# A change to a kernel

A Trainium2 kernel in Tile. Each change is traced through the code before it is run; then its result is given, and at the end why.

## The inputs

From the reference program:

~~~python
D_MODEL = 1024
BATCH = 1
SEQ = 256
DEPTH = 2
N_BRANCH = 4
HEAD_DIM = 64
BRANCH_WIDTH = D_MODEL // N_BRANCH
N_HEADS = BRANCH_WIDTH // HEAD_DIM
NORM_EPS = 1e-6
RW_DECAY_LORA = 64
RW_AAA_LORA = 64
RW_GATE_LORA = 128
RW_DECAY_SCALE = 0.606531
RW_LN_EPS = 64e-5
SB_BLOCK = 128
RET_CHUNK = 128
RET_GN_EPS = 1e-5
ROPE_BASE = 10000.0
CONV_WIDTH = 31
CONV_LN_EPS = 1e-5
D_FF = 2816
N_EXPERTS = 8
TOP_K = 2
D_FF_EXPERT = 1408
MOE_BLOCK = 256
RW_IN = 3 * BRANCH_WIDTH + RW_DECAY_LORA + RW_AAA_LORA + RW_GATE_LORA
SB_IN = 3 * BRANCH_WIDTH
RET_IN = 4 * BRANCH_WIDTH
CONV_IN = 2 * BRANCH_WIDTH
N_IN = RW_IN + SB_IN + RET_IN + CONV_IN
MIX_SPLITS = [RW_IN, RW_IN + SB_IN, RW_IN + SB_IN + RET_IN]
RW_SPLITS = [BRANCH_WIDTH, 2 * BRANCH_WIDTH, 3 * BRANCH_WIDTH,
             3 * BRANCH_WIDTH + RW_DECAY_LORA, 3 * BRANCH_WIDTH + RW_DECAY_LORA + RW_AAA_LORA]
N_A_LAYERS = DEPTH // 2
N_B_LAYERS = DEPTH - N_A_LAYERS
LRU_WIDTH = D_MODEL
LRU_HEADS = 8
def setup_inputs(seed=0):
    out = dict(first_inputs(seed))
    for name, value in second_inputs(seed + 1).items():
        if name != "x":
            out[name + "_2"] = value
    return out
def setup_inputs(seed=0):
    import zlib
    import numpy as np
    out = dict(_drawn_inputs(seed))
    spreads = {}
    factors = {'rw_k_k': 3.069,
     'rw_ln_b': 8.0,
     'conv_b': 4.878,
     'conv_ln_b': 8.0,
     'a_norm_2': 5.052,
     'a_gate_b_2': 8.0,
     'kv_norm_2': 8.0,
     'k_norm_2': 8.0,
     'cmp_pos_2': 28.139,
     'cmp_b1_2': 51.428,
     'cmp_b2_2': 37.368,
     'b_norm_2': 8.0,
     'b_gate_b_2': 64.0,
     'q_norm_2': 8.0,
     'f_norm_2': 3.169}
    for name, (base, spread) in spreads.items():
        noise = np.random.default_rng([zlib.crc32(name.encode()), seed]).standard_normal(out[name].shape)
        drawn = base * np.exp(spread * noise) if base else spread * noise
        out[name] = __import__('jax').numpy.asarray(drawn.astype(out[name].dtype))
    for name, factor in factors.items():
        out[name] = (out[name] * factor).astype(out[name].dtype)
    return out
~~~

## The kernel

This version passes the check below. Parts that the changes do not touch are left out, as marked.

~~~python
from contextlib import ExitStack, nullcontext
import numpy as np
import concourse.bass as bass
import concourse.tile as tile
from concourse import mybir
F32 = mybir.dt.float32
F32R = mybir.dt.float32r
BF16 = mybir.dt.bfloat16
I32 = mybir.dt.int32
U8 = mybir.dt.uint8
AF = mybir.ActivationFunctionType
ALU = mybir.AluOpType
AX = mybir.AxisListType
PSUM = bass.MemoryType.PSUM
RAW, NHL, SUB, MORE = 3, 3, 1024, 6
OFF = 2000
DEEP = dict(mix0=1, mix1=1)
HOW = dict(rec="00000000001010100")
SB = 4
P = 128
S = 256
D = 1024
KD = D // P
H = 4
HD = 64
C = 256
RWS = 0.606531
EPS = 1e-6
def _chunk_fm(w, cols, kgroups):
    out = []
    k = w.shape[0] // P
    wk = w.reshape(k, P, w.shape[1])
    for c in cols:
        k0 = 0
        for kg in kgroups:
            piece = wk[k0:k0 + kg][:, :, c]
            out.append(np.ascontiguousarray(piece.transpose(1, 0, 2)).reshape(P, -1))
            k0 += kg
    return out
QC = [np.arange(0, 512), np.concatenate([np.arange(512, 768), np.arange(1024, 1072)]), np.arange(768, 1024)]
def _cols(n, c):
    return [np.arange(i, min(i + c, n)) for i in range(0, n, c)]
class Pack:
    def __init__(self):
        self.parts, self.at, self.n = [], {}, 0
    def add(self, name, a):
        a = np.asarray(a, np.float32)
        self.at[name] = (self.n, a.shape[1])
        self.parts.append(a)
        self.n += a.shape[1]
    def col(self, name, v):
        v = np.asarray(v)
        self.add(name, v.reshape(-1, P).T)
    def row(self, name, v):
        v = np.asarray(v).reshape(1, -1)
        self.add(name, np.broadcast_to(v, (P, v.shape[1])))
    def array(self):
        return np.ascontiguousarray(np.concatenate(self.parts, axis=1))
def _pad_rows(w, top, total=P):
    out = np.zeros((total, w.shape[1]), np.float32)
    out[top:top + w.shape[0]] = w
    return out
# ... lines 63 to 88 left out
def masks():
    i = np.arange(P)
    c = {}
    c["sb"] = (i[:, None] < i[None, :]) & (i[:, None] // 32 == i[None, :] // 32)
    for lev in range(5):
        r, q = (i[:, None] % 32) >> lev, i[None, :32] >> lev
        c[f"mu{lev}"] = (q % 2 == 1) & (r == q - 1)
    return c
# ... lines 97 to 100 left out
    def tab(pos):
        ang = pos.astype(np.float32)[:, None] * fr[None, :]
        co, si = np.cos(ang), np.sin(ang)
        return np.concatenate([co, co], axis=1), np.concatenate([-si, si], axis=1)
# ... lines 105 to 119 left out
def mix_cols():
    rw = np.arange(1024)
    sb = 1024 + np.arange(768)
    ret = 1792 + np.arange(1024)
    cv = 2816 + np.arange(512)
    fm = [rw[:512], rw[512:], cv, ret[:512], ret[768:]]
    tm = [sb[:512], np.concatenate([sb[512:], ret[512:768]])]
    return fm, tm
def layout(inp, phases):
# ... lines 129 to 133 left out
    for l in range(2):
# ... lines 135 to 142 left out
        v.col("sbq", np.tile(g["sb_q_norm"][l], 2))
        v.col("sbk", np.tile(g["sb_k_norm"][l], 2))
# ... lines 145 to 220 left out
        pc = []
# ... lines 222 to 233 left out
class Prog:
    def __init__(self, ctx, tc, a, at, first):
        self.tc, self.nc, self.a, self.at = tc, tc.nc, a, at
        nc = self.nc
        self.cpool = ctx.enter_context(tc.tile_pool(name="cpool", bufs=1))
        self.ring = ctx.enter_context(tc.tile_pool(name="ring", bufs=1))
        self.act = ctx.enter_context(tc.tile_pool(name="act", bufs=1))
        self.pp = None
        self.ps = ctx.enter_context(tc.tile_pool(name="ps", bufs=1, space=PSUM))
        self.n = 0
        self.x = self.cpool.tile([P, KD, S], F32, name="x")
# ... lines 245 to 247 left out
        raw = self.ring.tile([P, 2048], F32, name=self.nm("raw"), tag="raw", bufs=RAW)
# ... lines 249 to 255 left out
        self.vec = self.cpool.tile([P, a["vec"].shape[1]], F32, name="vec")
        nc.scalar.dma_start(self.vec, a["vec"])
        self.cst = self.cpool.tile([P, a["cst"].shape[1]], F32, name="cst")
        self.msk = self.cpool.tile([P, a["msk"].shape[1]], U8, name="msk")
        self.pvec = None
        nc.sync.dma_start(self.cst[:, 0:2 * P], a["cst"][:, 0:2 * P])
        self.eps = {}
        for e in (1e-6, 1e-5, 64e-5):
            t = self.cpool.tile([P, 1], F32, name=f"eps{len(self.eps)}")
            nc.gpsimd.memset(t, e)
            self.eps[e] = t
        warm = self.cpool.tile([P, 1], F32, name="warm")
        nc.scalar.copy(warm, self.eps[1e-6])
    def keep_busy(self, n):
        o, any_ = self.bank("mx"), self.eps[1e-6].bitcast(BF16)[:, 0:1]
        for i in range(n):
            self.nc.tensor.matmul(o[:, :S], any_.to_broadcast([P, P]), any_.to_broadcast([P, S]), start=True, stop=True)
    def late(self):
        nc, a = self.nc, self.a
        if self.have_late:
            return
        self.have_late = True
        nc.sync.dma_start(self.cst[:, 2 * P:], a["cst"][:, 2 * P:])
        n = a["msk"].shape[1] // 2
        for i in range(2):
            m32 = self.ring.tile([P, 2048], F32, name=self.nm("raw"), tag="raw", bufs=RAW)
            nc.sync.dma_start(m32[:, 0:n], a["msk"][:, n * i:n * i + n])
            nc.gpsimd.tensor_copy(self.msk[:, n * i:n * i + n], m32[:, 0:n])
    def c(self, name):
        o, n = self.at["cst"][name]
        return self.cst[:, o:o + n]
    def v(self, name, j=None):
        vec, at = (self.vec, self.at["vec"]) if name in self.at["vec"] else self.pvec
        o, n = at[name]
        return vec[:, o:o + n] if j is None else vec[:, o + j:o + j + 1]
    def phase_vec(self, ap, at):
        t = self.t([ap.shape[1]], "pvec", 1)
        (self.nc.gpsimd if self.have_late else self.nc.sync).dma_start(t, ap)
        self.pvec = (t, self.at[at])
    def m(self, name):
        o, n = self.at["msk"][name]
        return self.msk[:, o:o + n]
    def nm(self, s):
        self.n += 1
        return f"{s}_{self.n}"
    def dbg(self, name, ap):
        if name in self.a:
            self.nc.sync.dma_start(self.a[name], ap)
    def bank(self, tag="lin"):
        return self.ps.tile([P, 512], F32, name=self.nm(tag), tag=tag, bufs=4)
    def t(self, shape, tag, bufs=2, dt=F32):
        return self.pp.tile([P] + list(shape), dt, name=self.nm(tag), tag=tag, bufs=bufs)
    def g(self, shape, tag, bufs=1, dt=F32):
        return self.act.tile([P] + list(shape), dt, name=self.nm(tag), tag=tag, bufs=bufs)
    def phase(self, name):
        prog = self
        class Phase:
            def __enter__(self):
                self.cm = prog.tc.tile_pool(name=prog.nm(name), bufs=1, reuse_waits="tile")
                prog.pp = self.cm.__enter__()
            def __exit__(self, *e):
                self.cm.__exit__(*e)
                prog.pp = None
        return Phase()
    def prefetch(self, w):
        for i in range(RAW):
            raw = self.ring.tile([P, 2048], F32, name=self.nm("raw"), tag="raw", bufs=RAW)
            self.nc.sync.dma_start(raw, w[i])
            self.ahead.append(raw)
    def piece(self, ap, k, n, lazy=False):
        nc = self.nc
        m = k * n
        raw = self.ahead.pop(0) if self.ahead and not self.own else None
        if raw is None:
            if not self.own and self.pieces % (RAW + self.more) < RAW:
                raw = self.ring.tile([P, 2048], F32, name=self.nm("raw"), tag="raw", bufs=RAW)
# ... lines 332 to 339 left out
        def part(k0):
            kc = min(per, k - k0)
            if self.parts % (NHL + self.deep) < NHL:
                hi = self.ring.tile([P, SUB], F32R, name=self.nm("whi"), tag="whi", bufs=NHL)
                lo = self.ring.tile([P, SUB], F32R, name=self.nm("wlo"), tag="wlo", bufs=NHL)
# ... lines 345 to 347 left out
            src = raw[:, k0 * n:(k0 + kc) * n]
            with self.tc.high_priority(offset=self.off):
                f = self.how.pop(0) if self.how else 0
                if first and k0 == 0:
# ... lines 352 to 417 left out
    def gained(self, d, gain, hi, lo):
        self.nc.scalar.activation(hi[:, d], self.x[:, d], AF.Copy, scale=self.v(gain, d))
        self.nc.vector.scalar_tensor_tensor(lo[:, d], self.x[:, d], self.v(gain, d), hi[:, d].bitcast(F32),
                                            op0=ALU.mult, op1=ALU.subtract)
    def squares(self, acc, gain, hi, lo, begin=None):
        nc = self.nc
        for j in range(KD // 2):
            sl = slice(2 * j, 2 * j + 2)
            if gain:
                with self.tc.high_priority(offset=2100) if j == 0 else nullcontext():
                    for d in (2 * j, 2 * j + 1):
                        self.gained(d, gain, hi, lo)
            if j == 0 and begin:
                self.begun = self.piece(*begin)
            if j == 0:
                nc.scalar.activation(acc, self.x[:, sl], AF.Square)
            else:
                sq = self.g([2, S], "nsq", 1)
                nc.scalar.activation(sq, self.x[:, sl], AF.Square)
                nc.vector.tensor_add(acc, acc, sq)
        nc.vector.tensor_add(acc[:, 0], acc[:, 0], acc[:, 1])
    def norm(self, gain, eps=EPS, want_row=True, want_col=False, begin=None):
        nc = self.nc
        if gain:
            x2 = self.x2 = self.g([KD, 2, S], "x2", 1, F32R)
            hi, lo = x2[:, :, 0], x2[:, :, 1]
        else:
            hi = lo = None
        acc = self.g([2, S], "nacc", 1)
        with self.tc.high_priority():
            self.squares(acc, gain, hi, lo, begin)
        rb = col = None
        if want_row:
            pb = self.bank("mx")
            nc.tensor.matmul(pb[:, :S], self.c("ones"), acc[:, 0], start=True, stop=True)
            rb = self.g([S], "rstd", 2)
            self.rnorm(rb, pb[:, :S], 1.0 / D, eps)
        if want_col:
            pc = self.bank("mx")
            for t in range(2):
                nc.tensor.matmul(pc[:, t:t + 1], acc[:, 0, t * P:(t + 1) * P], self.c("ones")[:, 0:1],
                                 start=True, stop=True)
            col = self.g([2], "rcol", 2)
            self.rnorm(col, pc[:, :2], 1.0 / D, eps)
        return hi, lo, rb, col
    def bc(self, ap, n, axis=1):
        return ap.unsqueeze(axis).to_broadcast([ap.shape[0], n, ap.shape[1]]) if axis == 1 else None
    def scaled(self, out, bank, rb):
        self.nc.vector.tensor_tensor(out, bank, self.bc(rb, 2), op=ALU.mult)
    def resid(self, j, bank):
        sl = slice(2 * j, 2 * j + 2)
        self.nc.vector.tensor_add(self.x[:, sl], self.x[:, sl], bank)
    def wide(self, w, first, kgroups, nf, x2, sink, tag):
        nc = self.nc
        nk = sum(kgroups)
        parts = []
        k0 = 0
        for g, kg in enumerate(kgroups):
            parts += [(k0 + a, kc, hi, lo) for a, kc, hi, lo in self.piece(w[first + g], kg, nf * P)]
# ... lines 477 to 497 left out
    def ffn(self, gain, w13, w2, between=None):
        nc = self.nc
        xhi, xlo, rb, _ = self.norm(gain)
        nff = 22
        g2 = self.t([nff, 2, S], "g2", 1, F32R)
        ghi, glo = g2[:, :, 0], g2[:, :, 1]
        tags = ("lin", "mx")
        for c in range(11):
            def sink(f, bank, c=c):
# ... lines 507 to 513 left out
                fb = self.sf
                nc.vector.tensor_tensor(fb, fb, self.bc(rb, 2), op=ALU.mult)
                if f == 1:
                    self.sa = fb
# ... lines 518 to 527 left out
            def sink(f, bank, j=j):
                for i in range(2):
                    nc.vector.tensor_add(self.x[:, 2 * j + f], self.x[:, 2 * j + f], bank[:, i])
# ... lines 531 to 536 left out
    def rows_bc(self, ap, shape):
        return ap.to_broadcast(shape)
    def transpose(self, out, in_):
        self.nc.tensor.transpose(out, in_, self.c("ident"))
    def rnorm(self, out, ps, scale, eps, shape=None):
        self.nc.scalar.activation(out, ps, AF.Sqrt, scale=scale, bias=self.eps[eps])
        self.nc.vector.reciprocal(out, out)
    def head_norm(self, y, tag, eps):
        nc = self.nc
        bufs = {"rp": 2, "s": SB}[tag]
        sq = self.t([2, S], tag, bufs)
        nc.scalar.activation(sq, y, AF.Square)
        vp = self.bank("mx").rearrange("p (f t) -> p f t", f=2)
        nc.tensor.matmul(vp, self.c("bmean"), sq, start=True, stop=True)
        rs = self.t([2, S], tag, bufs)
        self.rnorm(rs, vp, 1.0, eps)
        nc.vector.tensor_mul(y, y, rs)
    def log_exp(self):
        pin = self.tc.keep_in_program_order(self.nc.scalar.preload_act_table_set("natural_log_exp_and_others"))
        return self.tc.issue_after(pin.ins)
    def split(self, hi, lo, src):
        self.nc.scalar.copy(hi, src)
        return self.nc.vector.tensor_sub(lo, src, hi.bitcast(F32))
    def rwkv(self, l, X, y):
        nc = self.nc
        m, v, c = self.m, self.v, self.c
        T = lambda shape=(2, S), tag="rp", bufs=1, dt=F32: self.t(list(shape), tag, 2 if tag == "rp" else bufs, dt)
        CH = 2
        Xr, Xk, Xv, Xg = X
        ta = T([S], "rwta")
        nc.scalar.activation(ta[0:64], Xg[0:64, 0], AF.Tanh)
        nc.vector.tensor_copy(ta[64:128], Xg[64:128, 0])
        tg = T([S], "rwtg", 1)
        nc.scalar.activation(tg, Xg[:, 1], AF.Sigmoid)
        sw, av = T(tag="r1"), T(tag="r2")
        pbs = [self.bank("mx").rearrange("p (f t) -> p f t", f=2) for _ in range(2)]
        for f in range(2):
            for i, name in enumerate(("w2", "a2")):
                r0 = slice(i * HD, (i + 1) * HD)
                nc.tensor.matmul(pbs[i][:, f], v(name)[r0, f * P:(f + 1) * P], ta[r0], start=True, stop=True)
        for pb, dst, bias in zip(pbs, (sw, av), ("rw_w0", "rw_a0")):
            for f in range(2):
                nc.scalar.activation(dst[:, f], pb[:, f], AF.Sigmoid, bias=v(bias, f))
        cx = T([2, CH, P + 1], "r3")
        nc.gpsimd.memset(cx[:, :, :, 0:1], 0.0)
        for f in range(2):
            for ch in range(CH):
                nc.vector.tensor_tensor_scan(cx[:, f, ch, 1:], c("ones"), sw[:, f, ch * P:(ch + 1) * P], 0.0,
                                             op0=ALU.mult, op1=ALU.add)
        cm = T([2, CH, 2], "rwcm", 1)
# ... lines 587 to 590 left out
        for f in range(2):
            for ch in range(CH):
                nc.scalar.activation(ex[:, f, ch], cx[:, f, ch], AF.Exp, scale=-RWS, bias=cm[:, f, ch, 0:1])
                nc.scalar.activation(ei[:, f, ch], cx[:, f, ch, 1:], AF.Exp, scale=RWS, bias=cm[:, f, ch, 1:2])
        ecm = T([2], "rwec", 1)
        nc.scalar.activation(ecm, cm[:, :, 1, 1], AF.Exp)
        nc.vector.tensor_mul(ecm, ecm, ex[:, :, 0, P])
        sq, kk, kp = T(), T(tag="r3"), T(tag="rwkp", bufs=1)
        for f in range(2):
            nc.scalar.activation(sq[:, f], Xk[:, f], AF.Square, scale=v("rw_k_k", f))
        pb = self.bank("mx").rearrange("p (f t) -> p f t", f=2)
        nc.tensor.matmul(pb, c("bmean"), sq, start=True, stop=True)
        rn = T()
        nc.scalar.activation(rn, pb, AF.Sqrt, scale=float(HD))
        nc.vector.tensor_scalar(rn, rn, 1e-12, None, op0=ALU.max)
        nc.vector.reciprocal(rn, rn)
        omk = T([2], "rwok", 1)
        nc.vector.tensor_scalar(omk, v("rw_k_a"), -1.0, 1.0, op0=ALU.mult, op1=ALU.add)
        for f in range(2):
            nc.vector.scalar_tensor_tensor(kk[:, f], Xk[:, f], v("rw_k_k", f), rn[:, f],
                                           op0=ALU.mult, op1=ALU.mult)
            nc.vector.tensor_scalar(kp[:, f], av[:, f], v("rw_k_a", f), omk[:, f:f + 1],
                                    op0=ALU.mult, op1=ALU.add)
        nc.vector.tensor_mul(kp, kp, Xk)
        ar = T([2, 2, 2, P], "rwar", 1)
        kkc = kk.rearrange("p f (c t) -> p f c t", c=CH)
        for f in range(2):
            nc.vector.scalar_tensor_tensor(ar[:, f, :, 0], kkc[:, f], -1.0, ex[:, f, :, 0:P],
                                           op0=ALU.mult, op1=ALU.mult)
            nc.vector.tensor_mul(ar[:, f, :, 1], Xr[:, f].rearrange("p (c t) -> p c t", c=CH), ex[:, f, :, 1:])
        be, ka = T(tag="rwbe", bufs=1), T(tag="rwka", bufs=1)
# ... lines 622 to 626 left out
        pb = self.bank("mx").rearrange("p (c f d) -> p c f d", c=CH, f=2)
# ... lines 628 to 632 left out
        pb = self.bank("mx").rearrange("p (c f d) -> p c f d", c=2, f=2)
# ... lines 634 to 637 left out
        def products(src, ch):
            pbs = [self.bank("mx").rearrange("p (f i n) -> p f i n", i=2, f=2) for _ in range(2)]
            for f in range(2):
                for hf in range(2):
                    r0 = slice(hf * HD, (hf + 1) * HD)
                    nc.tensor.matmul(pbs[hf][:, f], src[r0, f, ch * P:(ch + 1) * P], ar[r0, f, ch],
                                     start=True, stop=True)
            return pbs
        tb, tb5, rv, N, x0 = [], [], [], [], []
        small = lambda tag: self.t([CH, H, 32], tag, 1)
        heads = lambda ap: ap.rearrange("p c h j -> p (c h) j")
        Np, Mp, a_ = small("rwta"), small("rwmp"), small("rwxp")
        x1 = self.t([CH, H, P], "rwx", 1)
        tri = [self.t([2, 2, H, P], tag, 1) for tag in ("rwtb", "macc")]
        nc.gpsimd.memset(x1, 0.0)
        for ch in range(CH):
# ... lines 654 to 663 left out
            for i, op in enumerate((ALU.is_gt, ALU.is_ge)):
                flat = tr[:, i].rearrange("p k h t -> p (k h) t")
                nc.gpsimd.affine_select(flat, flat, pattern=[[0, 2 * H], [1, P]], fill=0.0, base=0,
                                        channel_multiplier=-1, compare_op=op)
            x0.append(t32)
# ... lines 669 to 779 left out
        pb = self.bank("mx").rearrange("p (f t) -> p f t", f=2)
        nc.tensor.matmul(pb, c("bmean"), bo, start=True, stop=True)
        nc.vector.scalar_tensor_tensor(bo, pb, float(HD), Xv, op0=ALU.mult, op1=ALU.mult)
        nc.vector.tensor_add(y, y, bo)
        pb = self.bank("mx").rearrange("p (f t) -> p f t", f=2)
        for f in range(2):
            nc.tensor.matmul(pb[:, f], v("g2")[:, f * P:(f + 1) * P], tg, start=True, stop=True)
        nc.vector.tensor_mul(y, y, pb)
    def attend(self, at0, at1, vt, off):
# ... lines 789 to 801 left out
    def half(self, ap, hf):
        return ap.rearrange("p (f q) t -> p f q t", q=2)[:, :, hf]
    def scores(self, kz, q):
        nc = self.nc
        z = [self.bank("mx").rearrange("p (h t) -> p h t", h=2) for _ in range(2)]
        z1 = self.bank("mx").rearrange("p (h t) -> p h t", h=H)
        for f in range(2):
            for hf in range(2):
                nc.tensor.matmul(z[f][:, hf], kz[:, hf, f, 0:P], q[:, f], start=hf == 0, stop=hf == 1)
        for f in range(2):
            for hf in range(2):
                nc.tensor.matmul(z1[:, 2 * f + hf], kz[:, hf, f, P:], q[:, f, P:],
                                 start=f + hf == 0, stop=f + hf == 2)
        return z, z1
    def stick(self, l, qk, vt, y):
        nc = self.nc
        v, c = self.v, self.c
        T = lambda shape=(2, S), tag="s", bufs=SB, dt=F32: self.t(list(shape), tag, bufs, dt)
        ss = T([2, 8], "sbss", 1)
        for tb in range(2):
# ... lines 822 to 827 left out
        for tb in range(2):
# ... lines 829 to 874 left out
    def retention(self, l, pr, gt, vt, y):
        nc = self.nc
        v, c = self.v, self.c
        T = lambda shape=(2, S), tag="s", bufs=SB, dt=F32: self.t(list(shape), tag, bufs, dt)
# ... lines 879 to 896 left out
        for tb in range(2):
            nc.vector.tensor_tensor(vh[:, tb], vh[:, tb], mv[:, tb].unsqueeze(2).to_broadcast([P, H, HD]),
                                    op=ALU.subtract)
        z, z1 = self.scores(kz, q)
# ... lines 901 to 911 left out
    def conv(self, l, u, y):
        nc = self.nc
        v, c = self.v, self.c
        T = lambda shape=(2, S), tag="s", bufs=SB, dt=F32: self.t(list(shape), tag, bufs, dt)
# ... lines 916 to 927 left out
        nc.scalar.activation(sq, y, AF.Square)
        vp = self.bank("mx")
        for f in range(2):
            nc.tensor.matmul(vp[:, 0:S], c("cmean"), sq[:, f], start=f == 0, stop=f == 1)
        rs = T([S], "rwrv1", 1)
        self.rnorm(rs, vp[:, 0:S], 1.0, 1e-5)
        nc.vector.tensor_mul(y, y, self.bc(rs, 2))
        for f in range(2):
            nc.scalar.activation(y[:, f], y[:, f], AF.Silu, scale=v("conv_ln_w", f), bias=v("conv_ln_b", f))
    def mix(self, l):
        nc = self.nc
        v = self.v
        a = self.a
        T = lambda shape=(2, S), tag="s", bufs=SB, dt=F32: self.t(list(shape), tag, bufs, dt)
        xhi, xlo, rb, rc = self.norm(f"norm_mix{l}", want_col=True)
        w = a[f"Ww_in{l}"]
        if self.have_late:
# ... lines 945 to 948 left out
        X = [T(tag=t, bufs=1) for t in ("rwXr", "rwA", "rwXv", "rwB")]
        om = T([8], "rwom", 1)
        for ch in range(2):
            def sink(b, bank, ch=ch):
# ... lines 953 to 958 left out
                nc.gpsimd.memset(pt[:, :, 0:1], 0.0)
                self.scaled(pt[:, :, 1:], bank, rb)
                for f in range(2):
                    ft = 4 * ch + 2 * b + f
# ... lines 963 to 971 left out
            def sink(t, o, ch=ch):
                nc.scalar.activation((qk, vt)[ch][:, t], o, AF.Copy, scale=rc[:, t:t + 1])
# ... lines 974 to 976 left out
        def sink(b, bank):
            if b == 0:
                self.scaled(u[:, :, 30:], bank, rb)
            else:
                t = T()
                self.scaled(t, bank, rb)
                nc.scalar.activation(t, t, AF.Sigmoid)
                nc.vector.tensor_mul(u[:, :, 30:], u[:, :, 30:], t)
        self.fm(w, 8, [4, 4], 4, xhi, xlo, sink)
        pr = T([4, S], "retp", 1)
        self.fm(w, 10, [4, 4], 4, xhi, xlo, lambda b, bank: self.scaled(pr[:, 2 * b:2 * b + 2], bank, rb))
        gt = T(tag="gt", bufs=1)
        def sink(b, bank):
            self.scaled(gt, bank, rb)
            nc.scalar.activation(gt, gt, AF.Silu)
        self.fm(w, 12, [8], 2, xhi, xlo, sink)
        self.stick(l, qk, vt, br[1])
        self.retention(l, pr, gt, vt, br[2])
        self.conv(l, u, br[3])
        acc = T([KD, S], "macc", 1)
        sg = {}
        def gate(i):
            sg[i] = [acc[:, 0:4], acc[:, 4:8]] if i == 1 else [T([4, S], tag, 1) for tag in ("rwx", "rwar")]
            for ch in range(2):
                def sink(b, bank):
                    o = sg[i][ch][:, 2 * b:2 * b + 2]
                    self.scaled(o, bank, rb)
                    nc.scalar.activation(o, o, AF.Sigmoid)
                self.fm(a[f"Ww_gate{l}{i}"], 2 * ch, [4, 4], 4, xhi, xlo, sink)
        def branch(i):
# ... lines 1007 to 1009 left out
            def sink(b, bank):
                o = sg[i][b // 2][:, 2 * (b % 2):2 * (b % 2) + 2]
                sl = slice(2 * b, 2 * b + 2)
                if i == 0:
                    with self.tc.high_priority(offset=OFF):
                        nc.vector.tensor_mul(o, o, bank)
                        nc.vector.tensor_add(o, acc[:, sl], o)
                        self.split(mhi[:, sl], mlo[:, sl], o)
                    return
                nc.vector.tensor_mul(o, o, bank)
                if i != 1:
                    nc.vector.tensor_add(acc[:, sl], acc[:, sl], o)
            self.fm(a[f"Ww_branch{l}{i}"], 0, [2], 8, bhi, blo, sink, "mx", i == 0)
        for i in (1, 2, 3):
# ... lines 1024 to 1030 left out
    def moe(self, after):
        nc, c, v, a = self.nc, self.c, self.v, self.a
        T = lambda shape, tag, bufs=1, dt=F32: self.t(list(shape), tag, bufs, dt)
# ... lines 1034 to 1045 left out
        def tokens(q):
            for d in range(4 * q, 4 * q + 4):
                nc.scalar.activation(xg[:, d], self.x[:, d], AF.Copy, scale=v("norm_ffn1", d))
            out = []
            for tb in range(2):
                pt = self.bank("mx")
                for d in range(4):
                    self.transpose(pt[:, d * P:(d + 1) * P], xg[:, 4 * q + d, tb * P:(tb + 1) * P])
                out.append(pt)
            return out
        def token_split(q, pts):
            sl = slice(512 * q, 512 * (q + 1))
            for tb in range(2):
                self.split(hhi[:, tb, sl], hlo[:, tb, sl], pts[tb])
        pl = self.bank("mx").rearrange("p (t e) -> p t e", e=P)
        def logits(ks):
            for k in ks:
                for tb in range(2):
                    nc.tensor.matmul(pl[:, tb], self.x[:, k, tb * P:(tb + 1) * P], rg[:, k],
                                     start=k + tb == 0, stop=k + tb == KD)
        logits(range(KD))
        pts = [tokens(q) for q in range(2)]
        self.keep_busy(4)
        L = T([2, 8], "lg")
        nc.vector.tensor_copy(L, pl[:, 0:2, 0:8])
        gt, eq = T([2, 8, 8], "gt"), T([2, 8, 8], "eq")
        sel, cnt = T([2, 8], "sel", 1, BF16), T([2, 8], "cnt")
        lj = L.unsqueeze(2).to_broadcast([P, 2, 8, 8])
        le = L.unsqueeze(3).to_broadcast([P, 2, 8, 8])
        nc.vector.tensor_tensor(gt, lj, le, op=ALU.is_gt)
        nc.vector.tensor_tensor(eq, lj, le, op=ALU.is_equal)
        nc.vector.tensor_mul(eq, eq, v("jlte").rearrange("p (e j) -> p e j", e=8).unsqueeze(1)
                             .to_broadcast([P, 2, 8, 8]))
        nc.vector.tensor_add(gt, gt, eq)
        nc.vector.tensor_reduce(cnt, gt, axis=AX.X, op=ALU.add)
        nc.vector.tensor_scalar(sel, cnt, 2.0, None, op0=ALU.is_lt)
        pp = self.bank("mx")
        nc.tensor.matmul(pp[:, 0:16], tri, sel.rearrange("p t e -> p (t e)"), start=True, stop=False)
        nc.tensor.matmul(pp[:, 8:16], one, sel[:, 0], start=False, stop=True)
        pos = T([2, 8], "pos")
        nc.vector.scalar_tensor_tensor(pos, pp[:, 0:16].rearrange("p (t e) -> p t e", t=2), 1.0, sel,
                                       op0=ALU.add, op1=ALU.mult)
        for q in range(2):
            token_split(q, pts[q])
        gr = T([2, 8, 4], "gr", 1, F32R)
        def weights():
            _, _, _, rc = self.norm(None, want_row=False, want_col=True)
            gate, mx = T([2, 8], "gate"), T([2, 1], "mx1")
            nc.vector.tensor_reduce(mx, L, axis=AX.X, op=ALU.max)
            nc.vector.tensor_tensor(gate, L, mx.to_broadcast([P, 2, 8]), op=ALU.subtract)
            for tb in range(2):
                nc.scalar.activation(gate[:, tb], gate[:, tb], AF.Exp, scale=rc[:, tb:tb + 1])
            nc.vector.tensor_mul(gate, gate, sel)
            nc.vector.tensor_reduce(mx, gate, axis=AX.X, op=ALU.add)
            nc.vector.reciprocal(mx, mx)
            nc.vector.tensor_tensor(gate, gate, mx.to_broadcast([P, 2, 8]), op=ALU.mult)
            for i, src in enumerate((gate, rc.unsqueeze(2).to_broadcast([P, 2, 8]))):
                nc.vector.tensor_copy(gr[:, :, :, 2 * i], src)
                nc.vector.tensor_tensor(gr[:, :, :, 2 * i + 1], src, gr[:, :, :, 2 * i].bitcast(F32),
                                        op=ALU.subtract)
        mosti = T([1], "mosti", 1, I32)
        def longest():
            pcn = self.bank("mx")
            for tb in range(2):
                nc.tensor.matmul(pcn[:, 0:8], one, sel[:, tb], start=tb == 0, stop=tb == 1)
            most = T([1], "most")
            nc.vector.tensor_reduce(most, pcn[:, 0:8], axis=AX.X, op=ALU.max)
            nc.vector.tensor_copy(mosti, most)
        def experts(base):
            ps = pos
            if base:
                ps = T([2, 8], "pos2")
                nc.vector.tensor_scalar(ps, pos, float(-base), None, op0=ALU.add)
            rows = [None] * 4
            def gather(e2):
                G, GT, gs = T([2, 2, P], "G", 2, F32R), T([2, S], "GT", 2, F32R), T([2, 2], "gs", 2)
                for tb in range(2):
                    for i in range(2):
                        e = 2 * e2 + i
                        nc.vector.tensor_scalar(G[:, tb, i], v("iota"), ps[:, tb, e:e + 1], None, op0=ALU.is_equal)
                ehi, elo = T([KD, 2, P], "ehi", 2, F32R), T([KD, 2, P], "elo", 2, F32R)
                for d2 in range(4):
                    for src, dst in ((hhi, ehi), (hlo, elo)):
                        pt = self.bank("mx").rearrange("p (d n) -> p d n", d=2)
                        for i in range(2):
                            d = 2 * d2 + i
                            for tb in range(2):
                                nc.tensor.matmul(pt[:, i], src[:, tb, d * P:(d + 1) * P],
                                                 G[:, tb].rearrange("p e n -> p (e n)"), start=tb == 0, stop=tb == 1)
                        o = dst[:, 2 * d2:2 * d2 + 2].rearrange("p d e n -> p d (e n)")
                        (nc.vector.tensor_copy if e2 == 0 and src is hlo else nc.scalar.copy)(o, pt)
                rows[e2] = ehi, elo, gs, GT
                return G
            def slots(e2, G):
                ehi, elo, gs, GT = rows[e2]
                pg = self.bank("mx")[:, 0:8].rearrange("p (e n) -> p e n", e=2)
                for i in range(2):
                    for tb in range(2):
                        nc.tensor.matmul(pg[:, i], G[:, tb, i], gr[:, tb, 2 * e2 + i], start=tb == 0, stop=tb == 1)
                nc.vector.tensor_reduce(gs, pg.rearrange("p e (n h) -> p e n h", h=2), axis=AX.X, op=ALU.add)
                pt = self.bank("mx").rearrange("p (e t) -> p e t", e=2)
                for i in range(2):
                    for tb in range(2):
                        self.transpose(pt[:, i, tb * P:(tb + 1) * P], G[:, tb, i].bitcast(F32))
                nc.scalar.copy(GT, pt)
            G = gather(0)
            if not base:
                weights()
                longest()
# ... lines 1155 to 1164 left out
        reg = nc.values_load(mosti[0:1, 0:1], min_val=0, max_val=S)
        with self.tc.If(reg > P):
            experts(P)
        self.more, self.own = 0, False
    def expert(self, e, ehi, elo, gs, GT):
        nc = self.nc
        T = lambda shape, tag, bufs=1, dt=F32: self.t(list(shape), tag, bufs, dt)
        w13, w2 = self.a[f"Wm13{e}"], self.a[f"Wm2{e}"]
        ghi, glo = T([11, P], "ghi", 1, F32R), T([11, P], "glo", 1, F32R)
        rs = gs[:, 1:2]
        for ci, n in enumerate((512, 512, 384)):
            sa = T([512], "sa", 2)
            def sink_a(t, o):
                nc.scalar.activation(sa[:, :n], o, AF.Silu, scale=rs)
            def sink_b(t, o):
                nc.vector.scalar_tensor_tensor(sa[:, :n], o, rs, sa[:, :n], op0=ALU.mult, op1=ALU.mult)
                pt = self.bank("mx")
                for j in range(n // P):
                    self.transpose(pt[:, j * P:(j + 1) * P], sa[:, j * P:(j + 1) * P])
                sl = slice(4 * ci, 4 * ci + n // P)
                self.split(ghi[:, sl], glo[:, sl], pt[:, :n].rearrange("p (j s) -> p j s", s=P))
# ... lines 1186 to 1188 left out
        def scale(b, o):
            ns = slice(512 * b, 512 * (b + 1))
            nc.scalar.activation(yhi[:, ns], o, AF.Copy, scale=gs[:, 0:1])
            nc.vector.scalar_tensor_tensor(ylo[:, ns], o, gs[:, 0:1], yhi[:, ns].bitcast(F32),
                                           op0=ALU.mult, op1=ALU.subtract)
        def scatter(j):
            po = self.bank("mx").rearrange("p (d t) -> p d t", d=2)
            for i in range(2):
                ds = slice((2 * j + i) * P, (2 * j + i + 1) * P)
                nc.tensor.matmul(po[:, i], yhi[:, ds], GT, start=True, stop=False)
                nc.tensor.matmul(po[:, i], ylo[:, ds], GT, start=False, stop=True)
            self.resid(j, po)
        if e == 7:
            for b in range(2):
                def sink(t, o, b=b):
                    scale(b, o)
                    for j in (2 * b, 2 * b + 1):
                        scatter(j)
# ... lines 1207 to 1222 left out
    def rates(self):
        nc, lam = self.nc, self.v("lam")
        self.sc, self.nsc = (self.cpool.tile([P, 8], F32, name=n) for n in ("sc", "nsc"))
        u = self.t([8], "fa", 2)
        with self.log_exp():
            nc.scalar.activation(u, lam, AF.Abs)
            nc.scalar.activation(u, u, AF.Exp, scale=-1.0)
            nc.scalar.activation(u, u, AF.Ln, bias=1.0)
        nc.vector.tensor_scalar(self.sc, lam, -1.0, 0.0, op0=ALU.mult, op1=ALU.max)
        nc.vector.tensor_add(u, u, self.sc)
        nc.vector.tensor_scalar(self.sc, u, -8.0, None, op0=ALU.mult)
        nc.vector.tensor_scalar(self.nsc, u, 4.0, None, op0=ALU.mult)
    def recurrent(self):
        nc, c, v, a = self.nc, self.c, self.v, self.a
        T = lambda shape=(2, S), tag="t512", bufs=4, dt=F32: self.t(list(shape), tag, bufs, dt)
        self.keep_busy(10)
        xhi, xlo, rb, _ = self.norm("a_norm", begin=(a["Wa_in"][0], 4, 512))
        self.phase_vec(a["rvec"], "rvec")
        sc, nsc = self.sc, self.nsc
# ... lines 1242 to 1244 left out
        def conv(j, bank):
            xp = T([2, 3 + S], "xp", 2)
            nc.gpsimd.memset(xp[:, :, 0:3], 0.0)
            self.scaled(xp[:, :, 3:], bank, rb)
            x = xs[j] = T(tag=f"x{j}", bufs=1)
            for f in range(2):
                d = 2 * j + f
                nc.gpsimd.tensor_scalar(x[:, f], xp[:, f, 3:], v("cw", 24 + d), v("cb", d), op0=ALU.mult, op1=ALU.add)
                for k in range(3):
                    nc.vector.scalar_tensor_tensor(x[:, f], xp[:, f, k:k + S], v("cw", 8 * k + d), x[:, f],
                                                   op0=ALU.mult, op1=ALU.add)
        def gates(j):
# ... lines 1257 to 1259 left out
            for f in range(2):
                d = 2 * j + f
                for i in range(2):
                    o = (8 * i + d) * P
                    nc.tensor.matmul(pg[i][:, f], v("gw")[:, o:o + P], x[:, f], start=True, stop=True)
                nc.scalar.activation(als[j][:, f], pg[0][:, f], AF.Sigmoid, bias=v("gb", d))
                nc.scalar.activation(gis[j][:, f], pg[1][:, f], AF.Sigmoid, bias=v("gb", 8 + d))
                last.append(nc.scalar.activation(ths[j][:, f], als[j][:, f], AF.Tanh, scale=nsc[:, d:d + 1]))
            nc.vector.tensor_mul(gis[j], gis[j], x)
        def coefficients():
            with self.tc.issue_after(last[-1].ins):
                for j in range(4):
                    sq = nc.scalar.activation(ths[j], ths[j], AF.Sqrt)
                    if j < 2:
                        nc.vector.tensor_mul(gis[j], gis[j], ths[j])
            with self.tc.issue_after(sq.ins):
                for j in range(4):
                    for f in range(2):
                        d = 2 * j + f
                        ex = nc.scalar.activation(als[j][:, f], als[j][:, f], AF.Exp, scale=sc[:, d:d + 1])
            last.append(ex)
        def scan(j):
            if j > 1:
                nc.vector.tensor_mul(gis[j], gis[j], ths[j])
            nc.vector.scalar_tensor_tensor(ths[j], als[j], 1.0, gis[j], op0=ALU.add, op1=ALU.mult)
            for f in range(2):
                nc.vector.tensor_tensor_scan(xs[j][:, f], als[j][:, f], ths[j][:, f], 0.0, op0=ALU.mult, op1=ALU.add)
        def outs(j):
            sl = slice(2 * j, 2 * j + 2)
            with self.tc.issue_after(last[-1].ins):
                nc.scalar.activation(ys[j], ys[j], AF.Gelu_apprx_tanh)
            nc.vector.tensor_mul(ys[j], ys[j], xs[j])
            return self.split(yhi[:, sl], ylo[:, sl], ys[j])
        def sink2(j, bank):
            ys[j] = T(tag=f"y{j}", bufs=1)
            self.scaled(ys[j], bank, rb)
            if j > 1:
                with self.tc.issue_after(first[0].ins):
                    scan(j)
                    outs(j)
        W = a["Wa_in"]
# ... lines 1301 to 1305 left out
        def early():
            scan(0)
            first.append(outs(0))
            with self.tc.issue_after(first[0].ins):
                scan(1)
                outs(1)
# ... lines 1312 to 1334 left out
    def rope_tm(self, out, x, A, B):
        nc = self.nc
        n = x.shape[1]
        hd = HD // 2
        t = self.t([n, HD], "rope", 1)
        nc.vector.tensor_tensor(t[:, :, 0:hd], x[:, :, hd:], self.bc(B[:, 0:hd], n), op=ALU.mult)
        nc.vector.tensor_tensor(t[:, :, hd:], x[:, :, 0:hd], self.bc(B[:, hd:], n), op=ALU.mult)
        nc.vector.tensor_tensor(out, x, self.bc(A, n), op=ALU.mult)
        nc.vector.tensor_add(out, out, t)
    def tables(self, g, co, si, tag, n):
        nc = self.nc
        hd = HD // 2
        A, B = self.t([n, HD], tag + "A", 1), self.t([n, HD], tag + "B", 1)
        co = co.rearrange("p (n d) -> p n d", n=n)
        si = si.rearrange("p (n d) -> p n d", n=n)
        nc.vector.tensor_tensor(A, co, self.bc(g, n), op=ALU.mult)
        nc.vector.tensor_tensor(B[:, :, 0:hd], si[:, :, 0:hd], self.bc(g[:, hd:], n), op=ALU.mult)
        nc.vector.tensor_tensor(B[:, :, hd:], si[:, :, hd:], self.bc(g[:, 0:hd], n), op=ALU.mult)
        return A, B
    def nsa(self):
        nc, c, v, a = self.nc, self.c, self.v, self.a
        T = lambda shape=(2, S), tag="t512", bufs=2, dt=F32: self.t(list(shape), tag, bufs, dt)
# ... lines 1357 to 1364 left out
        nc.vector.tensor_copy(idb, c("ident"))
# ... lines 1366 to 1372 left out
        nc.gpsimd.tensor_copy(rep, c("ident").rearrange("p (g n) -> p g n", g=4).unsqueeze(2).to_broadcast([P, 4, 4, 32]))
# ... lines 1374 to 1390 left out
            def sink(t, o):
                nc.scalar.activation((kt, vt)[ch][:, t], o, AF.Copy, scale=rc[:, t:t + 1])
# ... lines 1393 to 1398 left out
        def qlin(ch):
            cols = QC[ch]
            def sink(t, o):
                n = 256 if ch else 512
                nc.scalar.copy(q[:, t, cols[0]:cols[0] + n], o[:, :n])
                if ch == 1:
                    nc.vector.scalar_tensor_tensor(gt[:, 1 - t], o[:, n:], rc[:, t:t + 1], v("gb"),
                                                   op0=ALU.mult, op1=ALU.add)
            self.tmaj(a["Wb_in"], 2 * ch, [4, 4], len(cols), bhi, blo, 2, sink)
# ... lines 1408 to 1423 left out
        def hidden(j, chi, clo):
            hid = T([S], "hid", 1)
            def sink(t, o):
                nc.vector.tensor_add(hid, o, v(f"b1{j}"))
                nc.scalar.activation(hid, hid, AF.Gelu_apprx_tanh)
            self.tmaj(a[f"Wc1{j}"], 0, [8, 8], 256, chi, clo, 1, sink)
            return hid
# ... lines 1431 to 1466 left out
        for tb in range(2):
# ... lines 1468 to 1489 left out
        def qstat(hb):
            h8 = slice(8 * hb, 8 * hb + 8)
            for tb in range(2):
                sq = T([512])
                nc.scalar.activation(sq, q[:, tb, 512 * hb:512 * hb + 512], AF.Square, scale=rc[:, tb:tb + 1])
                nc.vector.tensor_reduce(qs[:, 1 - tb, h8], sq.rearrange("p (h d) -> p h d", d=HD), axis=AX.X, op=ALU.add)
            self.rnorm(qs[:, :, h8], qs[:, :, h8], 1.0 / HD, EPS)
            for tb in range(2):
                nc.vector.tensor_scalar(qs[:, 1 - tb, h8], qs[:, 1 - tb, h8], rc[:, tb:tb + 1], HD ** -0.5,
                                        op0=ALU.mult, op1=ALU.mult)
            nc.vector.tensor_scalar(nqs[:, :, h8], qs[:, :, h8], -1.0, None, op0=ALU.mult)
        def qrope(hb):
            for tb in range(2):
                qr = qrs[tb] = T([8, HD], "qr", 2)
                self.rope_tm(qr, q[:, tb, 512 * hb:512 * hb + 512].rearrange("p (h d) -> p h d", d=HD),
                             qA[:, tb], qB[:, tb])
        qrs = {}
        def qprep(hb):
            for tb in range(2):
                qr = qrs[tb]
                pt = self.bank("mx").rearrange("p (f t) -> p f t", f=4)
                for f in range(4):
                    self.transpose(pt[:, f], qr[:, 2 * f:2 * f + 2].rearrange("p h d -> p (h d)"))
                nc.scalar.copy(qT[:, 4 * hb:4 * hb + 4, tb * P:(tb + 1) * P], pt)
# ... lines 1514 to 1641 left out
ALL = ("mix0", "ffn", "mix1", "moe", "rec", "f0", "nsa", "f1")
def kernel(**inputs):
# ... lines 1644 to 1646 left out
    arrays, at = layout(inputs, ALL)
    a = {}
    for name, x in arrays.items():
        a[name] = nc.dram_tensor(name, x.shape, mybir.dt.from_np(x.dtype), kind="ExternalInput").ap()
    a["out"] = nc.dram_tensor("out", (P, KD * S), F32, kind="ExternalOutput").ap()
# ... lines 1652 to 1657 left out
~~~

## The check

Each version is built for the chip and then run in the instruction-level simulator with its race detector on. The run must end, and the outputs must be finite and agree with the reference within bounds. A version can fail by a data race, a semaphore race, a deadlock, NaN or inf, wrong values, a read of memory that it has not written, or a refusal by the build. The simulator fills memory that was never written with NaN and refuses most reads of bytes that still belong to an earlier tile. Tile gives a tile its slot at its first write; tiles of one tag take their slots in the order in which the code first writes them, while other ready work may be reordered; a deadlock over slots is found when the kernel is built.

## Change 1, to the kernel above

~~~diff
--- before.py
+++ after.py
@@ -446,19 +446,20 @@
         acc = self.g([2, S], "nacc", 1)
         with self.tc.high_priority():
             self.squares(acc, gain, hi, lo, begin)
-        rb = col = None
+        pc = self.bank("mx")
+        for t in range(2):
+            nc.tensor.matmul(pc[:, t:t + 1], acc[:, 0, t * P:(t + 1) * P], self.c("ones")[:, 0:1],
+                             start=True, stop=True)
+        col = self.g([2], "rcol", 2)
+        self.rnorm(col, pc[:, :2], 1.0 / D, eps)
+        rb = None
         if want_row:
             pb = self.bank("mx")
-            nc.tensor.matmul(pb[:, :S], self.c("ones"), acc[:, 0], start=True, stop=True)
+            for t in range(2):
+                nc.tensor.matmul(pb[:, t * P:(t + 1) * P], col[:, t:t + 1].to_broadcast([P, P]), self.c("ident"),
+                                 start=True, stop=True)
             rb = self.g([S], "rstd", 2)
-            self.rnorm(rb, pb[:, :S], 1.0 / D, eps)
-        if want_col:
-            pc = self.bank("mx")
-            for t in range(2):
-                nc.tensor.matmul(pc[:, t:t + 1], acc[:, 0, t * P:(t + 1) * P], self.c("ones")[:, 0:1],
-                                 start=True, stop=True)
-            col = self.g([2], "rcol", 2)
-            self.rnorm(col, pc[:, :2], 1.0 / D, eps)
+            nc.scalar.copy(rb, pb[:, :S])
         return hi, lo, rb, col
     def bc(self, ap, n, axis=1):
         return ap.unsqueeze(axis).to_broadcast([ap.shape[0], n, ap.shape[1]]) if axis == 1 else None
@@ -549,8 +550,10 @@
         vp = self.bank("mx").rearrange("p (f t) -> p f t", f=2)
         nc.tensor.matmul(vp, self.c("bmean"), sq, start=True, stop=True)
         rs = self.t([2, S], tag, bufs)
-        self.rnorm(rs, vp, 1.0, eps)
-        nc.vector.tensor_mul(y, y, rs)
+        nc.scalar.activation(rs, vp, AF.Sqrt, bias=self.eps[eps])
+        for f in range(2):
+            nc.vector.reciprocal(rs[:, f], rs[:, f])
+            nc.vector.tensor_mul(y[:, f], y[:, f], rs[:, f])
     def log_exp(self):
         pin = self.tc.keep_in_program_order(self.nc.scalar.preload_act_table_set("natural_log_exp_and_others"))
         return self.tc.issue_after(pin.ins)
@@ -563,11 +566,12 @@
         T = lambda shape=(2, S), tag="rp", bufs=1, dt=F32: self.t(list(shape), tag, 2 if tag == "rp" else bufs, dt)
         CH = 2
         Xr, Xk, Xv, Xg = X
-        ta = T([S], "rwta")
-        nc.scalar.activation(ta[0:64], Xg[0:64, 0], AF.Tanh)
-        nc.vector.tensor_copy(ta[64:128], Xg[64:128, 0])
-        tg = T([S], "rwtg", 1)
-        nc.scalar.activation(tg, Xg[:, 1], AF.Sigmoid)
+        ta, tg = T([S], "rwta"), T([S], "rwtg", 1)
+        pin = self.tc.keep_in_program_order(nc.scalar.preload_act_table_set("sigmoid_and_others"))
+        with self.tc.issue_after(pin.ins):
+            nc.scalar.activation(ta[0:64], Xg[0:64, 0], AF.Tanh)
+            nc.vector.tensor_copy(ta[64:128], Xg[64:128, 0])
+            nc.scalar.activation(tg, Xg[:, 1], AF.Sigmoid)
         sw, av = T(tag="r1"), T(tag="r2")
         pbs = [self.bank("mx").rearrange("p (f t) -> p f t", f=2) for _ in range(2)]
         for f in range(2):
@@ -603,7 +607,8 @@
         rn = T()
         nc.scalar.activation(rn, pb, AF.Sqrt, scale=float(HD))
         nc.vector.tensor_scalar(rn, rn, 1e-12, None, op0=ALU.max)
-        nc.vector.reciprocal(rn, rn)
+        for f in range(2):
+            nc.vector.reciprocal(rn[:, f], rn[:, f])
         omk = T([2], "rwok", 1)
         nc.vector.tensor_scalar(omk, v("rw_k_a"), -1.0, 1.0, op0=ALU.mult, op1=ALU.add)
         for f in range(2):
@@ -1085,8 +1090,6 @@
         pos = T([2, 8], "pos")
         nc.vector.scalar_tensor_tensor(pos, pp[:, 0:16].rearrange("p (t e) -> p t e", t=2), 1.0, sel,
                                        op0=ALU.add, op1=ALU.mult)
-        for q in range(2):
-            token_split(q, pts[q])
         gr = T([2, 8, 4], "gr", 1, F32R)
         def weights():
             _, _, _, rc = self.norm(None, want_row=False, want_col=True)
@@ -1122,7 +1125,11 @@
                 for tb in range(2):
                     for i in range(2):
                         e = 2 * e2 + i
-                        nc.vector.tensor_scalar(G[:, tb, i], v("iota"), ps[:, tb, e:e + 1], None, op0=ALU.is_equal)
+                        g = nc.vector.tensor_scalar(G[:, tb, i], v("iota"), ps[:, tb, e:e + 1], None, op0=ALU.is_equal)
+                if e2 == base == 0:
+                    with self.tc.issue_after(g.ins):
+                        for q in range(2):
+                            token_split(q, pts[q])
                 ehi, elo = T([KD, 2, P], "ehi", 2, F32R), T([KD, 2, P], "elo", 2, F32R)
                 for d2 in range(4):
                     for src, dst in ((hhi, ehi), (hlo, elo)):
~~~

### Trace

1. The hunks in diff order.
- `norm`: the column statistic `col` (tag `rcol`, act pool, bufs 2, [P,2]) is now always computed through bank `pc` (tag `mx`, bufs 4). `rb` (tag `rstd`) is built from `col` by two matmuls into `pb` and a `nc.scalar.copy`.
- `head_norm`: `rnorm` inlined; reciprocal and multiply split over `f`.
- `rwkv` start: a preload of `sigmoid_and_others`, with Tanh, the copy and Sigmoid under `issue_after(pin.ins)`; tiles `ta`, `tg` unchanged.
- `rwkv`: the reciprocal of `rn` split over `f`.
- `moe`: the `token_split` loop removed after `pos`; it reads four `mx` banks `pts` and writes `hhi`, `hlo`.
- `gather`: the same loop added after the `G` writes when `e2 == base == 0`, under `issue_after(g.ins)`.

2. Values in `norm`. `pc[:, t]` = `acc[:, 0, tP:(t+1)P].T @ ones[:, 0:1]`, so `pc[p, t]` is the sum of squares of token tP+p and `col[p, t]` its reciprocal rms. Does the new pair rebuild the row form? The Trainium skill, TensorE: Matmul & The Clock Gate, states that a matmul gives `lhsT.T @ rhs`. Here `lhsT[k, m] = col[k, t]` and `rhs = ident`, so `out[m, n] = col[n, t]`. Trip t=0 fills columns 0..127 with tokens 0..127, trip t=1 columns 128..255 with tokens 128..255, on all 128 partitions. That is the old `rb`.

3. PSUM flags. Both matmuls into `pb` carry `start=True, stop=True` on disjoint columns. The second clears the bank's written-bits but leaves the data, and nothing accumulates afterwards. The copy reads `pb[:, :S]`, 256 columns, all written. `pc[:, :2]` has both columns written before `rnorm`.

4. Operands. `col[:, t:t + 1].to_broadcast([P, P])` keeps dim 0 as the 128 partitions and has a free step of 0; it is fp32 in SBUF at byte offset 0 or 4, element-aligned. `ident` is fp32 from `cst`, so the dtypes agree. `keep_busy` shows the builder taking a broadcast stationary operand in bf16; for fp32 the Trainium skill does not say. No printed rule is broken, and this stays as a residual build risk. The copy is ScalarE from PSUM to SBUF, which is legal.

5. Who writes `ident` before the first `norm`? `__init__` loads `cst[:, 0:2 * P]` and `late` loads the rest. `consts` is left out, so the offset of `ident` is not printed, nor is the point where `late` is first called. The early load is two 128-column blocks, and `ones` is the one the first `norm` already read. A first `norm` that reads `ident` from the late part would read unwritten memory; the printed lines neither show nor exclude that.

6. Tag `rcol`, two slots, now taken by every `norm`. A new `col` needs the slot of the `col` two calls back. In `mix`, `rc` is read in the sink `scale=rc[:, t:t + 1]`, with no other `norm` printed before it. In `ffn` and `recurrent`, `col` is dropped (`_`) and its last readers are the two `pb` matmuls. In `moe`, `rc` dies inside `weights`. In `nsa`, `rc` lives through `qstat`; the `norm` call there is left out, and two live columns fit two slots. No new SBUF tag appears.

7. Tag `mx` inside `norm`: `pc` is released after the Sqrt in `rnorm`, then `pb` after the copy. Callers with `want_row` alone take one more short-lived bank at phase start, with `keep_busy(10)` holding only a bank without readers. The call in `weights` takes `pc` only, as before.

8. `head_norm`. The dropped `scale=1.0` is the neutral value. `rs` is [2,S], written whole by the Sqrt; f=0 and f=1 cover both halves of `rs` and `y`. In `rwkv`, `rn[:, 0]` and `rn[:, 1]` are inverted after the `max` and before `kk[:, f]` reads them. Same arithmetic in both.

9. Table preload. The Trainium skill, ScalarE: Activation LUTs, lists tanh and sigmoid in `sigmoid_and_others`, and says the back end places a load before every activation needing one. `issue_after` adds edges only for ScalarE instructions, so the vector copy is unaffected. The pin is an earlier instruction with no data inputs, and edges run from it forward. `ta[0:64]`, `ta[64:128]` and `tg` are written as before.

10. `moe`, the `mx` ring by hand. First writes in order: `pl` (1), `pts[0][0]` (2), `pts[0][1]` (3), `pts[1][0]` (4). All four slots are now held. `pts[1][1]` (5) needs `pl` released by `tensor_copy(L, pl[:, 0:2, 0:8])`, which depends on the logits only. Then the four `pts` hold all four slots. The `keep_busy(4)` bank (6) and `pp` (7) each need a `pts` tile released, and the only readers of `pts` are the `split` calls in `token_split`: `nc.scalar.copy(hi, src)` and `nc.vector.tensor_sub(lo, src, ...)`.

11. Before the change those calls stood after `pos` in the text but depended only on `pts`, so the scheduler could run them early and free banks for (6) and (7). Does that freedom survive? Now each `tensor_sub` is a VectorE instruction traced under `issue_after(g.ins)`, and `g` is `nc.vector.tensor_scalar(G[:, 1, 1], v("iota"), ps[:, 1, 1:2], ...)` on the same engine. So all four subtractions are ordered behind `g`. The ScalarE copies get no edge, but a bank is released only after both readers.

12. Following `g` back: with `base` 0, `ps = pos`. `pos` is written from `pp[:, 0:16]`. `pp` is written by `matmul(pp[:, 0:16], tri, sel...)`, which needs an `mx` slot. The cycle: `pp` needs a slot, a slot needs a `tensor_sub`, the `tensor_sub` follows `g`, `g` needs `pos`, `pos` needs `pp`.

13. Can another order break it? Tiles of one tag are first written in code order, so `pp` cannot take the slot of `pl` ahead of `pts[1][1]`. `bank` fixes `bufs=4` and `pts` holds 2×2 = 4 tiles, so no fifth slot exists. The condition `e2 == base == 0` is true at `G = gather(0)` in the unconditional pass, outside the `If`. The `keep_busy` bank blocks first, for the same reason.

14. Remaining data flow in that hunk: `hhi` and `hlo` are written in `gather(0)` before the matmuls that read `src[:, tb, ...]`, and later gathers and `experts(P)` reuse them. That part is sound.

15. Weighing. The slot cycle of steps 10 to 13 holds on every schedule and is found when the kernel is built, so it comes before any simulated read, including the unconfirmed `ident` question of step 5. Only a refusal of the fp32 broadcast operand or the table name could come earlier, and no printed line points to one. The forecast is a deadlock over the `mx` slots in `moe`.

Verdict before the run: it deadlocks (chance of passing: 5 in 100).

### Result

The version deadlocked.

~~~text
DeadlockException: Deadlock detected!
Tile whi_1135_7948 (needed by I-7950, InstTensorCopy from kernel.py::355) is waiting for a slot of tag 'whi' of pool 'ring' (bufs=3); all of that tag's slots are held by whi_1128_7934, whi_1130_7938, whi_1133_7944.
Tile mx_1089_7790 (needed by I-7791, InstMatmult from kernel.py::272) is waiting for a slot of tag 'mx' of pool 'ps' (bufs=4); all of that tag's slots are held by mx_1085_7766, mx_1086_7771, mx_1087_7780, mx_1088_7785.
Tile raw_1186_8178 (needed by I-8179, InstDMACopy from kernel.py::334) is waiting for a slot of tag 'raw' of pool 'ring' (bufs=3); all of that tag's slots are held by raw_1132_7942, raw_1138_7978, raw_1180_8142.
Tile mraw_1202_8234 (needed by I-8235, InstDMACopy from kernel.py::334) is waiting for a slot of tag 'mraw' of pool 'moe_1078' (bufs=6); all of that tag's slots are held by mraw_1143_7988, mraw_1151_8032, mraw_1156_8042, mraw_1162_8078, mraw_1167_8088, mraw_1175_8132.
If the tiles on a line above must be live at the same time, raise bufs= for their tag or give some of them another tag.
  line 1659, in kernel: with tile.TileContext(nc) as tc:
~~~

## Trying a fix

Steps 10 to 12 found it: mx_1085 to mx_1088 are the four `pts`, and mx_1089, refused at line 272, is the `keep_busy(4)` bank ahead of `pp`. A repair must keep `pts` off the ring that `g` needs; tag `lin` keeps the new order whole.

~~~diff
--- before.py
+++ after.py
@@ -1054,5 +1054,5 @@
             out = []
             for tb in range(2):
-                pt = self.bank("mx")
+                pt = self.bank("lin")
                 for d in range(4):
                     self.transpose(pt[:, d * P:(d + 1) * P], xg[:, 4 * q + d, tb * P:(tb + 1) * P])
~~~

The four `pts` fill the four `lin` slots, so `mx` serves `pl`, `keep_busy` and `pp`, and `g` no longer waits on a subtraction. PSUM stays at eight banks. Later `lin` tiles wait for the splits, which wait only for `g`; a `lin` user in the left-out lines ahead of `g` would be a risk. The hidden offset of `ident`, read by the first `norm`, remains the larger doubt. Passing is more likely than not. Chance of passing: 74 in 100.

The patched version passed the check.

The run confirms that moving `pts` to `lin` breaks the slot cycle; it was not run on a chip. This cures the fault and keeps every hunk, but later `lin` tiles may wait for the splits. "A repair must keep `pts` off the ring" is too strong: dropping `issue_after(g.ins)` breaks the cycle too. "Wait only for `g`" is false: the ScalarE copies get no edge from `g`, and each `tensor_sub` also reads its bank and `hi`.

## Why change 1 failed

The rule comes from how Tile allots slots: a slot is freed after its tile's last reader, and one tag's tiles are first written in code order. An order edge must therefore not hold that reader behind an instruction that needs, itself or through its inputs, a later tile of the same tag which can get no slot until the reader has run. Before the change the same four banks were held, but `token_split` had no such edge and depended on `pts` alone.

On a chip. The build stops while the instructions are being ordered, so no program exists and nothing reaches a chip.

The trace in hindsight. Steps 10 to 13 decided it: the count of four `pts` banks against `bufs=4`, the edge from `g` to the subtractions, and the chain back to `pp`. The waiter that step 13 expected, the `keep_busy` bank, fits the message. Step 5 rested on the left-out lines that lay out `cst` and on the unprinted call of `late`, with a guess from the size of the early load; step 6 rested on the left-out `norm` call in `nsa`. The patched version keeps those lines, so for this check it settles the fp32 broadcast operand, the set name `sigmoid_and_others`, `ident` being written before the first `norm`, and two `rcol` slots being enough.

To carry over. When a change moves the last reader of a pooled tile under `issue_after`, count the tiles of that tag still live against `bufs`, and follow the anchor instruction's inputs back to see whether any of them needs a slot of the same tag.
